# A change to a kernel

A Trainium2 kernel in raw Bass. Each change is traced through the code before it is run; then its result is given, and at the end why.

## The inputs

From the reference program:

~~~python
D_MODEL = 1024
BATCH = 1
SEQ = 256
DEPTH = 1
N_META = 16
D_MIX = 2 * D_MODEL
SSD_HEAD_DIM = 64
SSD_HEADS = 24
D_SSD = SSD_HEADS * SSD_HEAD_DIM
SSD_GROUPS = 4
SSD_STATE = 128
SSD_CONV = 4
SSD_CHUNK = 128
D_XBC = D_SSD + 2 * SSD_GROUPS * SSD_STATE
D_SC = D_MIX - D_SSD
SC_CONV = 3
D_IN = D_SSD + D_XBC + SSD_HEADS + 3 * D_SC
PEER_HEADS = 8
PEER_KEYS = 128
PEER_EXPERTS = PEER_KEYS * PEER_KEYS
PEER_TOPK = 16
PEER_QDIM = 256
PEER_HALF = PEER_QDIM // 2
PEER_BLOCK = 512
EPS = 1e-6
DEPTH_2 = 2
N_A_LAYERS = DEPTH_2 // 2
N_B_LAYERS = DEPTH_2 - N_A_LAYERS
HG_EXPAND = 128
HG_HEADS = D_MODEL // HG_EXPAND
HG_DV = D_MODEL // HG_HEADS
HG_CHUNK = 32
ATT_HEAD_DIM = 64
ATT_Q_HEADS = D_MODEL // ATT_HEAD_DIM
ATT_KV_HEADS = 2
ATT_GROUP = ATT_Q_HEADS // ATT_KV_HEADS
WINDOW = 128
D_FF = 2816
CONV_WIDTH = 3
F32 = jnp.float32
_drawn_inputs = setup_inputs
def setup_inputs(seed=0):
    out = dict(first_inputs(seed))
    for name, value in second_inputs(seed + 1).items():
        if name != "x":
            out[name + "_2"] = value
    return out
def setup_inputs(seed=0):
    import zlib
    import numpy as np
    out = dict(_drawn_inputs(seed))
    spreads = {}
    factors = {'hg_norm_2': 3.036,
     'hg_lb_logits_2': 7.027,
     'hg_out_norm_2': 5.064,
     'kv_norm_2': 8.0,
     'attn_norm_2': 8.0,
     'attn_sinks_2': 83.793,
     'ffn_norm_2': 2.838,
     'ffn_conv_b_2': 4.368,
     'final_norm_2': 22.842}
    for name, (base, spread) in spreads.items():
        noise = np.random.default_rng([zlib.crc32(name.encode()), seed]).standard_normal(out[name].shape)
        drawn = base * np.exp(spread * noise) if base else spread * noise
        out[name] = __import__('jax').numpy.asarray(drawn.astype(out[name].dtype))
    for name, factor in factors.items():
        out[name] = (out[name] * factor).astype(out[name].dtype)
    return out
~~~

## The kernel

This version passes the check below. Parts that the changes do not touch are left out, as marked.

~~~python
from contextlib import ExitStack
import numpy as np
import concourse.bass as bass
from concourse import mybir
F32 = mybir.dt.float32
F32R = mybir.dt.float32r
U32 = mybir.dt.uint32
BF16 = mybir.dt.bfloat16
ACT = mybir.ActivationFunctionType
ALU = mybir.AluOpType
AX = mybir.AxisListType
P = 128
D = 1024
KT = D // P
SEQ = 256
TT = SEQ // P
META = 16
TM = META + SEQ
EPS = 1e-6
HEADS, HP, GROUPS, NST = 24, 64, 4, 128
# ... lines 21 to 26 left out
PH, TOPK = 8, 16
KEYS = 128
HG_H = 8
FF_T = 22
# ... lines 31 to 37 left out
N_WQ = N_WOUT + 16
N_U = N_WQ + 16
N_V = N_U + KEYS
N_HG = N_V + KEYS
N_HGO = N_HG + 32
# ... lines 43 to 47 left out
RING = 4
AHEAD = 3
# ... lines 50 to 62 left out
class Chain:
    def __init__(self, eng, sem):
        self.eng, self.sem, self.n, self.dyn = eng, sem, 0, 0
    def inc(self, ins):
        self.n += 1
        ins.then_inc(self.sem, 1)
    def wait(self):
        self.eng.wait_ge(self.sem, self.dyn + self.n)
    def link(self, ins):
        self.inc(ins)
        self.wait()
def steps(eng, count, unroll, body, chain=None, per=0):
# ... lines 75 to 93 left out
def build(nc, t):
    ctx = ExitStack()
    with ctx:
        def sb(name, width, dt=F32):
            return ctx.enter_context(nc.sbuf_tensor(name, [P, width], dt))
        def sem(name):
            return ctx.enter_context(nc.semaphore(name))
# ... lines 101 to 108 stand in the diff
        vec = sb("vec", NVEC)
        ident = sb("ident", P)
        iota = sb("iota", P)
        tiny = sb("tiny", 64)
        arena = sb("arena", 32768)
        bank = [ctx.enter_context(nc.psum_tensor(f"bank{i}", [P, 512], F32)) for i in range(8)]
        def V(name, i=0, n=1):
            o = VEC[name][0]
            if isinstance(i, int):
                return vec[:, o + i:o + i + n]
            return vec[:, bass.ds(i + o, n)]
# ... lines 120 to 128 left out
        hi_ready = sem("hi_ready")
        lo_ready = sem("lo_ready")
        slabs_done = sem("slabs_done")
        bank_done = sem("bank_done")
        up_evac = sem("up_evac")
# ... lines 134 to 136 left out
        y_hi = sem("y_hi")
        y_lo = sem("y_lo")
# ... lines 139 to 146 left out
        nt_done, tr_done, nhi_done, nlo_done = (sem(n) for n in ("nt_done", "tr_done", "nhi_done", "nlo_done"))
        h_done = sem("h_done")
        out_done = sem("out_done")
        S = {}
        def s(name):
            if name not in S:
                S[name] = sem(name)
            return S[name]
        block = ctx.enter_context(nc.Block())
        def slot(n0, r):
            return (n0 + r) % RING
        def at(n0, i, r, U):
            return n0 + r + i * U
# ... lines 160 to 189 left out
        def up(pe, n0, u0, i, r, U, T, t0=0, Tall=SEQ, uU=None, between=None, x_ready=None):
            n, u = at(n0, i, r, U), at(u0, i, r, U if uU is None else uU)
            q, b = slot(n0, r), (u0 + r) % 2
            pe.wait_ge(lo_ready, n + 1)
            pe.wait_ge(up_evac, u + 1)
            for k in range(KT):
                w = slice(q * 1024 + k * P, q * 1024 + (k + 1) * P)
                x = slice(k * Tall + t0, k * Tall + t0 + T)
                if x_ready is not None:
                    pe.wait_ge(nlo_done, x_ready + k + 1)
                nc.tensor.matmul(bank[b][:, 0:T], whi[:, w], xhi[:, x], start=k == 0, stop=False)
                nc.tensor.matmul(bank[b][:, 0:T], whi[:, w], xlo[:, x], start=False, stop=False)
                last = nc.tensor.matmul(bank[b][:, 0:T], wlo[:, w], xhi[:, x], start=False,
# ... lines 203 to 208 stand in the diff
            q, b = slot(n0, r), (u0 + r) % 2
            pe.wait_ge(lo_ready, n + 1)
            pe.wait_ge(up_evac, u + 1)
            for tt in range(TT):
# ... lines 213 to 220 left out
        def up_wide(pe, n0, k, bank_free=None):
# ... lines 222 to 239 left out
        def down(pe, n0, d0, i, r, U, dU=None, dr=None, first=False):
            dU, dr = (U if dU is None else dU), (r if dr is None else dr)
            n, d = at(n0, i, r, U), at(d0, i, dr, dU)
            q, yq = slot(n0, r), (d0 + dr) % 2
            pe.wait_ge(lo_ready, n + 1)
            pe.wait_ge(y_lo, d + 1)
            for tt in range(TT):
                y = slice(yq * SEQ + tt * P, yq * SEQ + (tt + 1) * P)
                for nh in range(2):
                    last = down_half(bank[4 + 2 * tt + nh][:, :], y, nh, q, first)
            last.then_inc(slabs_done, 1)
# ... lines 251 to 271 left out
        D_V = 16
        D_HGO = D_V + KEYS
# ... lines 274 to 345 left out
        def turn_dve(dve, a, row=None):
            def add(b):
# ... lines 348 to 419 left out
        TURN_BANK = ((2, 0), (3, 0), (4, 0), (4, 1), (5, 0), (5, 1), (6, 0), (6, 1))
        def turned(j):
            b, half = TURN_BANK[j]
# ... lines 423 to 439 left out
        def lo_base(a, again=0):
            return KT + KT * a + (KT if a > T_ATT else 0) + KT * again
        def turn_hi(act, a, gain, again=0):
            for j in range(KT):
                b = TURN_BANK[j][0] - 2
                act.wait_ge(tr_done, KT + 5 * a + b + 1)
                ins = nc.scalar.activation(xhi[:, j * SEQ:(j + 1) * SEQ], turned(j), ACT.Copy, scale=V(gain, j))
# ... lines 447 to 467 left out
        def col(ap, i, r, U, width=SEQ):
# ... lines 469 to 478 left out
        DTR, DTA, DTE, DTT, AT, ACS, DST = (c(TM) for _ in range(7))
# ... lines 480 to 497 left out
        CHUNK = (slice(0, META), slice(META, META + P), slice(META + P, TM))
        CW = (META, P, P)
# ... lines 500 to 579 left out
            def step(i, r):
                split_hi(act, 2 + AHEAD, i, r, 4)
                first(2, i, r)
                silu(1, i, r)
# ... lines 584 to 627 left out
                ins = nc.vector.tensor_tensor_scan(ACS[a, CHUNK[c]], V("one")[a, :].to_broadcast([HEADS, CW[c]]),
                                                   AT[a, CHUNK[c]], 0.0, ALU.mult, ALU.add)
# ... lines 630 to 781 left out
            nc.tensor.matmul(bank[7][:, 0:HEADS], V("one")[a, :].to_broadcast([HEADS, P]), LDG[a, :],
                             start=True, stop=True).then_inc(s("elb_mm"), 1)
# ... lines 784 to 915 left out
        def gate(pool, m):
# ... lines 917 to 933 left out
        def down_act(act, n0, d0, count, src):
            y_act(act, n0, d0, 0, 0, 4, col(src, 0, 0, 4), 2)
            def step(i, r):
                y_act(act, n0 + 1, d0 + 1, i, r, 4, col(src, i, r + 1, 4), 2)
                split_hi(act, n0 + AHEAD, i, r, 4)
            steps(act, count - 1, 4, step)
        def down_dve(dve, n0, d0, count, src):
            y_dve(dve, d0, 0, 0, 4, col(src, 0, 0, 4))
            def step(i, r):
                y_dve(dve, d0 + 1, i, r, 4, col(src, i, r + 1, 4))
                split_lo(dve, n0 + AHEAD, i, r, 4)
# ... lines 945 to 977 left out
        def dve_wout(dve):
            def normed(k):
                y = YS[:, k * SEQ:(k + 1) * SEQ]
                g = k // GT
                nc.vector.scalar_tensor_tensor(out=y, in0=y, scalar=V("ssd_norm", k),
                                               in1=bank[2 + g // 2][:, (g % 2) * SEQ:(g % 2 + 1) * SEQ],
                                               op0=ALU.mult, op1=ALU.mult).then_inc(s("y_normed"), 1)
# ... lines 985 to 1006 left out
        QT = c(2 * PH * SEQ)
        KEY = c(2 * PH * KEYS)
        SC = c(TT * 2 * PH * KEYS)
# ... lines 1010 to 1023 stand in the diff
        G = arena
        HR = h[:, 0:4 * SEQ]
        I1T, I2T = h[:, 4 * SEQ:5 * SEQ], h[:, 5 * SEQ:6 * SEQ]
# ... lines 1027 to 1039 stand in the diff
            turn_pe(pe, T_WQ)
            up(pe, N_WQ, U_WQ, 0, 0, 4, SEQ, x_ready=lo_base(T_WQ))
            steps(pe, 15, 4, lambda i, r: up(pe, N_WQ + 1, U_WQ + 1, i, r, 4, SEQ))
            pe.wait_ge(s("keys_in"), 16)
            pe.wait_ge(up_evac, U_U + 2)
# ... lines 1045 to 1075 left out
            def step(i, r):
                up(pe, N_U + E1, U_U + E1, i, r, 4, SEQ, between=lambda: pair(i, r, 0))
                pair(i, r, 1)
# ... lines 1079 to 1081 left out
        def act_peer(act, chain):
# ... lines 1083 to 1096 left out
            act.wait_ge(s("h_spilled"), 16)
            def gelu(n0, u0, i, r):
                act.wait_ge(slabs_done, at(n0, i, r, 4) + 1 + RING)
                k = at(n0 - N_U, i, r, 4)
                q = (n0 - N_U + r) % 4
                act.wait_ge(spill_sem(q), rounds(n0 - N_U, i, r, 4) * 16 + 16)
                nc.scalar.activation(HR[:, q * SEQ:(q + 1) * SEQ], bank[(u0 + r) % 2][:, 0:SEQ], ACT.Gelu)\
                    .then_inc(up_evac, 1)
# ... lines 1105 to 1114 stand in the diff
            act.wait_ge(s("h_spilled"), 16)
            nc.scalar.activation(GT_COLS, bank[5][:, 0:SEQ], ACT.Copy).then_inc(s("gate_cols"), 1)
            for k in range(COLS_AT, E1):
                split_hi(act, N_U + k + AHEAD, 0, 0, 4)
                gelu(N_U + k, U_U + k, 0, 0)
            act.wait_ge(s("cols"), 1)
            def g_out(i, r):
# ... lines 1122 to 1147 left out
        def dve_peer(dve, chain):
# ... lines 1149 to 1152 left out
            def half(tt, hs):
                k = tt * 2 * PH + hs
                dve.wait_ge(s("scores_in"), tt * 4 + hs // 4 + 1)
                src = SC[:, k * KEYS:(k + 1) * KEYS]
                lo, hi = slice(k * 16, k * 16 + 8), slice(k * 16 + 8, k * 16 + 16)
                best16(src, SC2, V16[:, lo], V16[:, hi], I16[:, lo], I16[:, hi])
# ... lines 1159 to 1166 left out
            def pairs(tt, hd):
                a = (tt * 2 * PH + 2 * hd) * TOPK
                grid = CAND.rearrange("p (a b) -> p a b", b=TOPK)
                chain.link(nc.vector.tensor_tensor(
                    grid, V16[:, a:a + TOPK].unsqueeze(2).to_broadcast([P, TOPK, TOPK]),
                    V16[:, a + TOPK:a + 2 * TOPK].unsqueeze(1).to_broadcast([P, TOPK, TOPK]), ALU.add))
                k = (tt * PH + hd) * TOPK
                best16(CAND, CAND2, BEST[:, k:k + 8], BEST[:, k + 8:k + 16], POS[:, k:k + 8], POS[:, k + 8:k + 16])
            def places(tt):
                pos = POS[:, tt * NHK:(tt + 1) * NHK].bitcast(U32)
                ab = AB[:, 2 * tt * NHK:(2 * tt + 2) * NHK].bitcast(U32)
# ... lines 1178 to 1201 stand in the diff
                                        b[:, :, 0:1].to_broadcast([P, TT * PH, TOPK]), ALU.subtract)\
# ... lines 1203 to 1211 stand in the diff
                chain.link(nc.vector.tensor_reduce(GSUM, g3, AX.X, ALU.add))
# ... lines 1213 to 1235 stand in the diff
                c1 = lambda ap: ap[:, n:n + 1] if isinstance(n, int) else ap[:, bass.ds(n, 1)]
                nc.vector.tensor_scalar(HOT1[:, y % 2 * P:(y % 2 + 1) * P], iota[:, :], c1(I1T), c1(GT_COLS),
                                        ALU.is_equal, ALU.mult).then_inc(s("hot_a"), 1)
# ... lines 1239 to 1245 left out
            def step(i, r):
                one_token(i, r, 0)
                one_token(i, r, 1)
                split_lo(dve, N_U + E1 + AHEAD, i, r, 4)
                one_token(i, r, 2)
                one_token(i, r, 3)
                four_tokens(1, i, r)
# ... lines 1253 to 1283 left out
            split_lo(dve, N_V + KEYS - 2 + AHEAD, 0, 0, 4)
        def pool_peer(pool, chain):
# ... lines 1286 to 1309 stand in the diff
        def sp_peer_loads(sp):
# ... lines 1311 to 1369 left out
        FG, QQ, KK, CUM, VT, GS = (c(HG_H * SEQ) for _ in range(6))
        QK = [c(HG_H * SEQ), c(HG_H * SEQ)]
# ... lines 1372 to 1377 left out
        OSS, OMS, ORT, ORS = (c(16) for _ in range(4))
        ONC = c(1)
# ... lines 1380 to 1386 stand in the diff
        def pe_hgrn(pe):
            turn_pe(pe, T_HG)
            up(pe, N_HG, U_HG, 0, 0, 4, SEQ, x_ready=lo_base(T_HG))
# ... lines 1390 to 1428 left out
            def read_out(half):
                for tt in range(TT):
                    for hd in range(4 * half, 4 * half + 4):
# ... lines 1432 to 1435 left out
                        else:
                            nc.tensor.matmul(o, CR[:, hd * P:(hd + 1) * P], v(0), start=True, stop=False)
# ... lines 1438 to 1465 stand in the diff
            turn_act(act, T_HG)
            turn_hi(act, T_HG, "hg_norm")
            split_hi(act, N_HG - 1 + AHEAD, 0, 0, 4)
# ... lines 1469 to 1479 left out
            for j in range(8):
# ... lines 1481 to 1488 left out
                if j >= 4:
                    act.wait_ge(slabs_done, N_HG + 8 + j + 1 + RING)
                    nc.scalar.activation(QQ[:, j * SEQ:(j + 1) * SEQ], bank[(U_HG + j) % 2][:, 0:SEQ], ACT.Silu)\
                        .then_inc(up_evac, 1)
                if j == 5:
                    nc.scalar.activation(QQ[:, 0:4 * SEQ], QQ[:, 0:4 * SEQ], ACT.Silu).then_inc(s("q_silu"), 1)
            def split(k):
                split_hi(act, N_HG + 16 + k + AHEAD, 0, 0, 4)
            def level_exp(x):
                m = span_of(x)
                act.wait_ge(s("dcum"), 2 * x + 2)
# ... lines 1500 to 1525 stand in the diff
                    act.wait_ge(s("o_mm"), 2 * half + tt + 1)
                    nc.scalar.activation(OSQ[:, b * 512:(b + 1) * 512], bank[4 + b][:, :], ACT.Square)\
                        .then_inc(s("o_sq"), 1)
# ... lines 1529 to 1546 stand in the diff
        def dve_hgrn(dve, chain):
# ... lines 1548 to 1569 left out
            def residual(tt):
                q = slice(tt * D, (tt + 1) * D)
                nc.vector.tensor_scalar(h[:, q], UT[:, q], TRS[:, tt:tt + 1], None, ALU.mult).then_inc(s("x2"), 1)
            for j in range(8):
                split_lo(dve, N_HG + j + AHEAD, 0, 0, 4)
                if j == 1:
                    dve.wait_ge(s("x2_rt"), 2)
                    chain.link(nc.vector.reciprocal(TRS, TR1))
                if j in (1, 2):
                    residual(j - 1)
# ... lines 1580 to 1587 stand in the diff
                    dve.wait_ge(slabs_done, N_HG + 8 + j + 1 + RING)
                    nc.vector.tensor_copy(QQ[:, j * SEQ:(j + 1) * SEQ], bank[(U_HG + j) % 2][:, 0:SEQ])\
                        .then_inc(up_evac, 1)
# ... lines 1591 to 1594 left out
                        nc.vector.tensor_tensor_scan(CUM[:, q], V("one").to_broadcast([P, SEQ]), FG[:, q], 0.0,
                                                     ALU.mult, ALU.add).then_inc(s("cum"), 1)
            dve.wait_ge(s("onr_tr"), 1)
            nc.vector.tensor_copy(ONC, bank[7][:, 0:1]).then_inc(s("onc"), 1)
            def split(k):
                split_lo(dve, N_HG + 16 + k + AHEAD, 0, 0, 4)
            def q_side(x):
                m = span_of(x)
                dve.wait_ge(s("e_q"), x + 1)
                e = QK[x % 2].rearrange("p (b w) -> p b w", w=2 * m)
                q3 = QQ.rearrange("p (b w) -> p b w", w=2 * m)
                nc.vector.tensor_tensor(e[:, :, m:2 * m], e[:, :, m:2 * m], q3[:, :, m:2 * m], ALU.mult)\
                    .then_inc(s("qk_q"), 1)
            def take(x):
                at = PLACE_OF[x]
# ... lines 1610 to 1623 left out
            dve.wait_ge(up_evac, U_HG + 16 + 2)
            dve.wait_ge(s("q_silu"), 1)
            dve.wait_ge(s("scores_zero"), 1)
            dve.wait_ge(s("masks"), 16)
# ... lines 1628 to 1644 stand in the diff
                    dve.wait_ge(s("o_sq"), 2 * half + tt + 1)
                    nc.vector.tensor_reduce(OSS[:, 4 * b:4 * b + 4],
                                            OSQ[:, b * 512:(b + 1) * 512].rearrange("p (h d) -> p h d", d=P),
                                            AX.X, ALU.add).then_inc(s("o_ss"), 1)
# ... lines 1649 to 1668 stand in the diff
                nc.vector.scalar_tensor_tensor(out=ylo[:, yq * SEQ:(yq + 1) * SEQ], in0=turned_y(j), scalar=ONC,
                                               in1=yhi[:, yq * SEQ:(yq + 1) * SEQ].bitcast(F32), op0=ALU.mult,
# ... lines 1671 to 1679 stand in the diff
        def pool_hgrn(pool, chain):
            pool.wait_ge(y_new, KEYS)
            pool.dma_start(GROW, t["final_norm"]).then_inc(s("last_row"), 16)
# ... lines 1683 to 1712 stand in the diff
                body(n0 + 2 + 3 * (r + z), u0 + 2 + 2 * (r + z), d0 + 1 + r + z, i, 1 + r + z)
            return step
# ... lines 1715 to 1731 stand in the diff
            cb = XBC_T + FF_T * f
# ... lines 1733 to 1735 left out
            def body(n, u, d, i, j, first=False):
                x = d - d0 + i * 4
                b = (d - d0) % 2
# ... lines 1739 to 1754 stand in the diff
                    act.wait_ge(slabs_done, n + i * 12 + RING)
                yq = d % 2
                nc.scalar.activation(yhi[:, yq * SEQ:(yq + 1) * SEQ], YB[:, b * SEQ:(b + 1) * SEQ], ACT.Copy)\
# ... lines 1758 to 1760 left out
        def dve_ffn(dve, f, chain):
            n0, u0, d0, a = FFN[f]
# ... lines 1763 to 1766 left out
            def body(n, u, d, i, j, first=False):
# ... lines 1768 to 1788 stand in the diff
                dve.wait_ge(y_hi, d + i * 4 + 1)
                nc.vector.tensor_tensor(ylo[:, yq * SEQ:(yq + 1) * SEQ], y,
                                        yhi[:, yq * SEQ:(yq + 1) * SEQ].bitcast(F32), ALU.subtract)\
                    .then_inc(y_lo, 1)
# ... lines 1793 to 2131 left out
~~~

## The check

Each version is built for the chip and then run in the instruction-level simulator with its race detector on. The run must end, and the outputs must be finite and agree with the reference within bounds. A version can fail by a data race, a semaphore race, a deadlock, NaN or inf, wrong values, a read of memory that it has not written, or a refusal by the build. The simulator fills memory that was never written with NaN and refuses most reads of bytes that still belong to an earlier tile.

## Change 1, to the kernel above

~~~diff
--- before.py
+++ after.py
@@ -101,8 +101,8 @@
         raw = sb("raw", RING * 1024)
         whi = sb("whi", RING * 1024, F32R)
         wlo = sb("wlo", RING * 1024, F32R)
-        xhi = sb("xhi", KT * TM, F32R)
-        xlo = sb("xlo", KT * TM, F32R)
+        x2 = sb("x2", 2 * KT * TM, F32R)
+        xhi, xlo = x2[:, 0:KT * TM], x2[:, KT * TM:2 * KT * TM]
         yhi = sb("yhi", 2 * SEQ, F32R)
         ylo = sb("ylo", 2 * SEQ, F32R)
         h = sb("h", TT * D)
@@ -203,6 +203,23 @@
                                         stop=k == KT - 1)
                 if between and k == KT // 2 - 1:
                     between()
+            last.then_inc(slabs_done, 1)
+        def up_halves(pe, n0, u0, i, r, U, uU=None, x_ready=None):
+            n, u = at(n0, i, r, U), at(u0, i, r, U if uU is None else uU)
+            q, b = slot(n0, r), (u0 + r) % 2
+            pe.wait_ge(hi_ready, n + 1)
+            pe.wait_ge(up_evac, u + 1)
+            for k in range(KT):
+                w = slice(q * 1024 + k * P, q * 1024 + (k + 1) * P)
+                both = x2[:, :].rearrange("p (s c) -> p s c", s=2)[:, :, k * SEQ:(k + 1) * SEQ]
+                if x_ready is not None:
+                    pe.wait_ge(nlo_done, x_ready + k + 1)
+                nc.tensor.matmul(bank[b][:, :], whi[:, w], both, start=k == 0, stop=k == KT - 1)
+            pe.wait_ge(lo_ready, n + 1)
+            for k in range(KT):
+                w = slice(q * 1024 + k * P, q * 1024 + (k + 1) * P)
+                last = nc.tensor.matmul(bank[b][:, SEQ:2 * SEQ], wlo[:, w], xhi[:, k * SEQ:(k + 1) * SEQ],
+                                        start=False, stop=k == KT - 1, skip_group_check=True)
             last.then_inc(slabs_done, 1)
         def up_tokens(pe, n0, u0, i, r, U):
             n, u = at(n0, i, r, U), at(u0, i, r, U)
@@ -1010,14 +1027,15 @@
         SC2 = c(KEYS)
         V16 = c(TT * 2 * PH * TOPK)
         I16 = c(TT * 2 * PH * TOPK)
-        I16F = c(TT * 2 * PH * TOPK)
+        LISTS = c(TT * PH * TOPK).bitcast(BF16)
         CAND = c(TOPK * TOPK)
         CAND2 = c(TOPK * TOPK)
         BEST = c(TT * PH * TOPK)
         POS = c(TT * PH * TOPK)
         AB = c(TT * 2 * PH * TOPK)
-        ABF = c(TT * 2 * PH * TOPK)
-        EQ = c(TT * 2 * PH * TOPK * TOPK)
+        PLACE = c(TT * PH * TOPK).bitcast(BF16)
+        SIXTEEN = c(PH * TOPK * TOPK // 2).bitcast(BF16)
+        EQ = c(TT * PH * TOPK * TOPK).bitcast(BF16)
         II = c(TT * 2 * PH * TOPK)
         GATE = c(TT * PH * TOPK)
         GSUM = c(TT * PH)
@@ -1027,13 +1045,13 @@
         GT_COLS = h[:, 6 * SEQ:7 * SEQ]
         PRD = h[:, 4 * SEQ:6 * SEQ]
         E1 = 64
-        COLS_AT = E1 - 1
+        COLS_AT = E1 - 4
         TPS = SEQ // (KEYS - E1)
         HOT1 = h[:, 7 * SEQ:8 * SEQ]
         HOT2 = (ylo, yhi)
         NHK = PH * TOPK
         def pool_splits(k):
-            return k % 2 == 1 and (k < 24 or 30 <= k < 50)
+            return k % 2 == 1 and k < 58
         def spill_sem(q):
             return s(f"act_moved{q}")
         def pe_peer(pe):
@@ -1105,10 +1123,11 @@
             def step1(i, r):
                 split_hi(act, N_U + AHEAD, i, r, 4)
                 gelu(N_U, U_U, i, r)
-            steps(act, E1 - 8, 4, step1)
-            act.wait_ge(s("gate_x"), 1)
-            nc.scalar.activation(GATE, GATE, ACT.Exp).then_inc(s("gate_e"), 1)
-            for k in range(E1 - 8, COLS_AT):
+            steps(act, E1 - 12, 4, step1)
+            for k in range(E1 - 12, COLS_AT):
+                if k == E1 - 10:
+                    act.wait_ge(s("gate_x"), 1)
+                    nc.scalar.activation(GATE, GATE, ACT.Exp).then_inc(s("gate_e"), 1)
                 split_hi(act, N_U + k + AHEAD, 0, 0, 4)
                 gelu(N_U + k, U_U + k, 0, 0)
             act.wait_ge(s("cols_tr"), 1)
@@ -1178,24 +1197,36 @@
                 chain.inc(nc.vector.tensor_scalar(ab[:, 0:NHK], pos, 4, None, ALU.logical_shift_right))
                 chain.link(nc.vector.tensor_scalar(ab[:, NHK:2 * NHK], pos, 15, None, ALU.bitwise_and))
                 q = slice(2 * tt * NHK, (2 * tt + 2) * NHK)
-                chain.inc(nc.vector.tensor_copy(ABF[:, q], ab))
-                nc.vector.tensor_copy(I16F[:, q], I16[:, q].bitcast(U32)).then_inc(s("places"), 1)
-                chain.wait()
+                chain.link(nc.vector.tensor_copy(
+                    PLACE[:, q].rearrange("p (s k h) -> p s k h", s=2, k=TOPK),
+                    ab.rearrange("p (s h k) -> p s k h", s=2, h=PH)))
+                chain.link(nc.vector.tensor_copy(
+                    LISTS[:, q].rearrange("p (s a h) -> p s a h", s=2, a=TOPK),
+                    I16[:, q].bitcast(U32).rearrange("p (h s a) -> p s a h", s=2, h=PH)))
+            def eq(tt, side):
+                k = 2 * tt + side
+                return EQ[:, k * NHK * TOPK:(k + 1) * NHK * TOPK]
             def one_hots(tt, side):
                 k = 2 * tt + side
-                nc.vector.tensor_tensor(
-                    EQ[:, k * NHK * TOPK:(k + 1) * NHK * TOPK].rearrange("p (n a) -> p n a", a=TOPK),
-                    iota[:, 0:TOPK].unsqueeze(1).to_broadcast([P, NHK, TOPK]),
-                    ABF[:, k * NHK:(k + 1) * NHK].unsqueeze(2).to_broadcast([P, NHK, TOPK]), ALU.is_equal)\
-                    .then_inc(s("places"), 1)
-            def numbers(tt, sides=(0, 1)):
-                for side in sides:
-                    k = 2 * tt + side
-                    dve.wait_ge(s("picked"), k + 1)
-                    chain.link(nc.vector.tensor_reduce(
-                        II[:, k * NHK:(k + 1) * NHK],
-                        EQ[:, k * NHK * TOPK:(k + 1) * NHK * TOPK].rearrange("p (n a) -> p n a", a=TOPK),
-                        AX.X, ALU.add))
+                chain.link(nc.vector.tensor_tensor(
+                    eq(tt, side).rearrange("p (a n) -> p a n", a=TOPK),
+                    PLACE[:, k * NHK:(k + 1) * NHK].unsqueeze(1).to_broadcast([P, TOPK, NHK]),
+                    SIXTEEN.rearrange("p (a n) -> p a n", a=TOPK), ALU.is_equal))
+            def picked(tt, side):
+                k = 2 * tt + side
+                e4 = eq(tt, side).rearrange("p (a k h) -> p a k h", a=TOPK, k=TOPK)
+                chain.link(nc.vector.tensor_tensor(
+                    e4, e4, LISTS[:, k * NHK:(k + 1) * NHK].rearrange("p (a h) -> p a h", a=TOPK).unsqueeze(2)
+                    .to_broadcast([P, TOPK, TOPK, PH]), ALU.mult))
+            def numbers(tt, side):
+                e = eq(tt, side)
+                for w in (8 * NHK, 4 * NHK, 2 * NHK):
+                    chain.link(nc.vector.tensor_tensor(e[:, 0:w], e[:, 0:w], e[:, w:2 * w], ALU.add))
+                k = 2 * tt + side
+                chain.link(nc.vector.tensor_tensor(
+                    II[:, k * NHK:(k + 1) * NHK].rearrange("p (h k) -> p k h", h=PH),
+                    e[:, 0:NHK].rearrange("p (k h) -> p k h", k=TOPK),
+                    e[:, NHK:2 * NHK].rearrange("p (k h) -> p k h", k=TOPK), ALU.add))
             def gate_x():
                 b = BEST.rearrange("p (h k) -> p h k", k=TOPK)
                 nc.vector.tensor_tensor(GATE.rearrange("p (h k) -> p h k", k=TOPK), b,
@@ -1203,9 +1234,13 @@
                     .then_inc(s("gate_x"), 1)
             units = []
             for tt in range(TT):
-                units += [lambda tt=tt, hs=hs: half(tt, hs) for hs in range(2 * PH)]
-                units += [lambda tt=tt, hd=hd: pairs(tt, hd) for hd in range(PH)]
-                units += [lambda tt=tt: places(tt), lambda tt=tt: one_hots(tt, 0), lambda tt=tt: one_hots(tt, 1)]
+                units += [(1.5, lambda tt=tt, hs=hs: half(tt, hs)) for hs in range(2 * PH)]
+                units += [(2.7, lambda tt=tt, hd=hd: pairs(tt, hd)) for hd in range(PH)]
+                if tt:
+                    units += [(0.5, gate_x)]
+                units += [(1.4, lambda tt=tt: places(tt))]
+                units += [(us, lambda tt=tt, side=side, step=step: step(tt, side))
+                          for side in range(2) for us, step in ((1.3, one_hots), (1.3, picked), (2.1, numbers))]
             def gates():
                 dve.wait_ge(s("gate_e"), 1)
                 g3 = GATE.rearrange("p (h k) -> p h k", k=TOPK)
@@ -1213,23 +1248,29 @@
                 chain.link(nc.vector.reciprocal(GSUM, GSUM))
                 nc.vector.tensor_tensor(g3, g3, GSUM.unsqueeze(2).to_broadcast([P, TT * PH, TOPK]), ALU.mult)\
                     .then_inc(s("gates"), 1)
-            units.insert(len(units) - 2, gate_x)
-            units.insert(len(units) - 1, lambda: numbers(0, (0,)))
-            units.append(lambda: numbers(0, (1,)))
-            units += [lambda: numbers(1, (0,)), lambda: numbers(1, (1,)), gates]
+            def columns():
+                dve.wait_ge(s("cols_tr"), 1)
+                dve.wait_ge(s("h_spilled"), 16)
+                chain.link(nc.vector.tensor_copy(h[:, 4 * SEQ:6 * SEQ], bank[4][:, :]))
+                dve.wait_ge(s("gate_cols"), 1)
+                chain.link(nc.vector.memset(SC2[:, 0:1], 0.0))
+                nc.vector.memset(SC2[:, 0:1], 0.0).then_inc(s("cols"), 1)
+            dve.wait_ge(s("sixteen"), TOPK)
+            spent, nxt = 0.0, 0
             for k in range(E1):
                 if not pool_splits(k):
                     if k and pool_splits(k - 1):
                         dve.wait_ge(lo_ready, N_U + k + AHEAD)
                     split_lo(dve, N_U + k + AHEAD, 0, 0, 4)
-                if k < len(units):
-                    units[k]()
-            dve.wait_ge(s("cols_tr"), 1)
-            dve.wait_ge(s("h_spilled"), 16)
-            chain.link(nc.vector.tensor_copy(h[:, 4 * SEQ:6 * SEQ], bank[4][:, :]))
-            dve.wait_ge(s("gate_cols"), 1)
-            chain.link(nc.vector.memset(SC2[:, 0:1], 0.0))
-            nc.vector.memset(SC2[:, 0:1], 0.0).then_inc(s("cols"), 1)
+                spent = max(spent, 2.75 * (k - 1)) + (0.0 if pool_splits(k) else 1.25)
+                while nxt < len(units) and (spent + units[nxt][0] <= 2.75 * (k + 1) or k == E1 - 2):
+                    spent += units[nxt][0]
+                    units[nxt][1]()
+                    nxt += 1
+                if k == E1 - 8:
+                    gates()
+                if k == COLS_AT + 1:
+                    columns()
             def one_token(i, r, y):
                 n = i * (4 * TPS) + r * TPS + y
                 dve.wait_ge(s("hot_free"), n - 2 + 1 + TPS)
@@ -1286,24 +1327,16 @@
             pool.wait_ge(s("y_sq"), GROUPS)
             pool.wait_ge(y_lo, 16)
             pool.dma_start(KEY, t["keys"]).then_inc(s("keys_in"), 16)
-            for tt in range(TT):
-                for k in ((range(24), range(24, 50))[tt]):
-                    if pool_splits(k):
-                        n = N_U + k + AHEAD
-                        pool.wait_ge(lo_ready, n)
-                        pool.wait_ge(hi_ready, n + 1)
-                        q = slice(slot(n, 0) * 1024, (slot(n, 0) + 1) * 1024)
-                        nc.gpsimd.tensor_tensor(wlo[:, q], raw[:, q], whi[:, q].bitcast(F32), ALU.subtract)\
-                            .then_inc(lo_ready, 1)
-                pool.wait_ge(s("places"), 3 * (tt + 1))
-                for side in range(2):
-                    k = 2 * tt + side
-                    eq = EQ[:, k * NHK * TOPK:(k + 1) * NHK * TOPK]
-                    lists = I16F[:, 2 * tt * NHK:(2 * tt + 2) * NHK]\
-                        .rearrange("p (h s a) -> p h s a", s=2, a=TOPK)[:, :, side, :]
-                    e4 = eq.rearrange("p (h k a) -> p h k a", k=TOPK, a=TOPK)
-                    nc.gpsimd.tensor_tensor(e4, e4, lists.unsqueeze(2).to_broadcast([P, PH, TOPK, TOPK]),
-                                            ALU.mult).then_inc(s("picked"), 1)
+            for a in range(TOPK):
+                nc.gpsimd.memset(SIXTEEN[:, a * NHK:(a + 1) * NHK], float(a)).then_inc(s("sixteen"), 1)
+            for k in range(E1):
+                if pool_splits(k):
+                    n = N_U + k + AHEAD
+                    pool.wait_ge(lo_ready, n)
+                    pool.wait_ge(hi_ready, n + 1)
+                    q = slice(slot(n, 0) * 1024, (slot(n, 0) + 1) * 1024)
+                    nc.gpsimd.tensor_tensor(wlo[:, q], raw[:, q], whi[:, q].bitcast(F32), ALU.subtract)\
+                        .then_inc(lo_ready, 1)
             pool.wait_ge(y_new, 13 * D // SEQ)
             pool.dma_start(H_OLD, t["h_spill"]).then_inc(s("h_back"), 16)
             pool.dma_start(G_FINAL, t["g_final"]).then_inc(s("row_in"), 16)
@@ -1380,7 +1413,7 @@
         CKN = c(HG_H * SEQ)
         OO, OSQ = QK[0], QK[1]
         LEVEL_ORDER = (8, 0, 1, 2, 3, 4, 5, 6, 7)
-        AFTER = {8: (2,), 0: (3, 4), 1: (5,), 2: (6, 7), 3: (8,), 4: (9, 10), 5: (11,), 6: (12, 13), 7: (14, 15)}
+        AFTER = {8: (2,), 0: (3,), 1: (4, 5), 2: (6, 7), 3: (8, 9), 4: (10,), 5: (11, 12), 6: (), 7: (13,)}
         PLACE_OF = {x: at for at, x in enumerate(LEVEL_ORDER)}
         def span_of(x):
             return ((P,) + LEVELS[:-1])[x]
@@ -1438,28 +1471,45 @@
                             last = nc.tensor.matmul(o, PP[:, hd * SEQ + P:(hd + 1) * SEQ], v(1),
                                                     start=False, stop=True)
                     last.then_inc(s("o_mm"), 1)
+            def wide_last(nh):
+                for z in range(2):
+                    n = N_HG + 16 + 14 + z
+                    q = slot(n, 0)
+                    if nh == 0:
+                        pe.wait_ge(lo_ready, n + 1)
+                    w = slice(q * 1024 + nh * 512, q * 1024 + (nh + 1) * 512)
+                    for tt in range(TT):
+                        x = slice((6 + z) * SEQ + tt * P, (6 + z) * SEQ + (tt + 1) * P)
+                        o = bank[2 * tt + nh][:, :]
+                        nc.tensor.matmul(o, xhi[:, x], whi[:, w], start=False, stop=False)
+                        nc.tensor.matmul(o, xhi[:, x], wlo[:, w], start=False, stop=False)
+                        last = nc.tensor.matmul(o, xlo[:, x], whi[:, w], start=False, stop=z == 1)
+                        if nh and tt:
+                            last.then_inc(slabs_done, 1)
+                        elif z:
+                            last.then_inc(s("gate_mm"), 1)
             def turned_out(half):
-                pe.wait_ge(s("o_gated"), 8 * half + 8)
+                pe.wait_ge(s("o_gated"), 2 * half + 2)
                 for j in range(4):
                     for tt in range(TT):
                         c = tt * D + (4 * half + j) * P
-                        last = nc.tensor.transpose(bank[j][:, half * SEQ + tt * P:half * SEQ + (tt + 1) * P],
+                        last = nc.tensor.transpose(turned_y(4 * half + j)[:, tt * P:(tt + 1) * P],
                                                    OO[:, c:c + P], ident[:, :])
-                    last.then_inc(s("o_tr"), 1)
+                    if j % 2:
+                        last.then_inc(s("o_tr"), 1)
             read_out(0)
             read_out(1)
-            pe.wait_ge(s("g_out"), 4)
+            wide_last(0)
+            wide_last(1)
             turned_out(0)
             down(pe, N_HGO, D_HGO, 0, 0, 4, first=True)
             down(pe, N_HGO + 1, D_HGO + 1, 0, 0, 4)
-            down(pe, N_HGO + 2, D_HGO + 2, 0, 0, 4)
-            pe.wait_ge(y_lo, D_HGO + 4)
             turned_out(1)
-            for j in (3, 4, 5):
+            for j in (2, 3, 4, 5):
                 down(pe, N_HGO + j, D_HGO + j, 0, 0, 4)
             down_last(pe, N_HGO + 6, D_HGO + 6)
         def turned_y(j):
-            return bank[j % 4][:, j // 4 * SEQ:(j // 4 + 1) * SEQ]
+            return bank[j // 4 + 2 * (j % 4 // 2)][:, (j % 2) * SEQ:(j % 2 + 1) * SEQ]
         def halves(ap, half):
             return ap.rearrange("p (t a h) -> p a t h", t=TT, a=2)[:, half]
         def act_hgrn(act, chain):
@@ -1500,26 +1550,6 @@
                 e = QK[x % 2].rearrange("p (b w) -> p b w", w=2 * m)
                 nc.scalar.activation(e[:, :, m:2 * m], e[:, :, m:2 * m], ACT.Exp).then_inc(s("e_q"), 1)
                 nc.scalar.activation(e[:, :, 0:m], e[:, :, 0:m], ACT.Exp, scale=-1.0).then_inc(s("e_k"), 1)
-            level_exp(0)
-            split(0)
-            level_exp(1)
-            for k in (1, 2, 3):
-                split(k)
-            for x in range(2, 8):
-                level_exp(x)
-                for k in AFTER[x - 2]:
-                    split(k + 1)
-                    if k == 7:
-                        act.wait_ge(slabs_done, N_HG + 16 + 8 + RING)
-                        for b in range(4):
-                            nc.scalar.activation(VT[:, b * 512:(b + 1) * 512], bank[b][:, :], ACT.Copy)\
-                                .then_inc(s("v_out"), 1)
-            for k in (12, 13, 14):
-                split(k + 1)
-            nc.scalar.activation(tiny[:, 29:30], V("one"), ACT.Silu)
-            act.wait_ge(slabs_done, N_HG + 32 + RING)
-            for b in (0, 2, 1, 3):
-                nc.scalar.activation(GS[:, b * 512:(b + 1) * 512], bank[b][:, :], ACT.Silu).then_inc(s("g_out"), 1)
             def squares(half):
                 for tt in range(TT):
                     b = 2 * tt + half
@@ -1529,18 +1559,46 @@
             def roots(half):
                 act.wait_ge(s("o_ms"), half + 1)
                 nc.scalar.activation(halves(ORT, half), halves(OMS, half), ACT.Sqrt).then_inc(s("o_rt"), 1)
+            def gates(half):
+                for tt in range(TT):
+                    b = 2 * tt + half
+                    if half and tt:
+                        act.wait_ge(slabs_done, N_HG + 32 + RING)
+                    else:
+                        act.wait_ge(s("gate_mm"), 2 * half + tt + 1)
+                    nc.scalar.activation(GS[:, b * 512:(b + 1) * 512], bank[b][:, :], ACT.Silu)\
+                        .then_inc(s("g_out"), 1)
             def y(j):
-                act.wait_ge(s("o_tr"), j + 1)
+                act.wait_ge(s("o_tr"), j // 2 + 1)
                 act.wait_ge(slabs_done, N_HGO + j - 2 + 1 + RING)
                 yq = (D_HGO + j) % 2
                 nc.scalar.activation(yhi[:, yq * SEQ:(yq + 1) * SEQ], turned_y(j), ACT.Copy, scale=ONC)\
                     .then_inc(y_hi, 1)
+            level_exp(0)
+            split(0)
+            split(1)
+            level_exp(1)
+            for x in LEVEL_ORDER:
+                for k in AFTER[x]:
+                    if k == 8:
+                        act.wait_ge(slabs_done, N_HG + 16 + 8 + RING)
+                        for b in range(4):
+                            nc.scalar.activation(VT[:, b * 512:(b + 1) * 512], bank[b][:, :], ACT.Copy)\
+                                .then_inc(s("v_out"), 1)
+                    split(k)
+                if x + 2 < 8:
+                    level_exp(x + 2)
+            split(14)
+            nc.scalar.activation(tiny[:, 28:29], V("one"), ACT.Sqrt)
             squares(0)
-            nc.scalar.activation(tiny[:, 28:29], V("one"), ACT.Sqrt)
             squares(1)
             roots(0)
             roots(1)
+            nc.scalar.activation(tiny[:, 29:30], V("one"), ACT.Silu)
+            gates(0)
+            split(15)
             y(0)
+            gates(1)
             for j in range(7):
                 y(j + 1)
                 split_hi(act, N_HGO + j + AHEAD, 0, 0, 4)
@@ -1580,8 +1638,26 @@
                 if j:
                     forget(j - 1)
             forget(7)
+            def differences(x):
+                m = span_of(x)
+                if x >= 2:
+                    dve.wait_ge(s("level_mm"), 16 * (PLACE_OF[x - 2] + 1))
+                e = QK[x % 2].rearrange("p (b w) -> p b w", w=2 * m)
+                c3 = CUM.rearrange("p (b w) -> p b w", w=2 * m)
+                k3 = CKN.rearrange("p (b w) -> p b w", w=2 * m)
+                ref = c3[:, :, m - 1:m].to_broadcast([P, HG_H * SEQ // (2 * m), m])
+                nc.vector.tensor_tensor(e[:, :, m:2 * m], c3[:, :, m:2 * m], ref, ALU.subtract)\
+                    .then_inc(s("dcum"), 1)
+                nc.vector.tensor_tensor(e[:, :, 0:m], k3[:, :, 0:m], ref, ALU.subtract).then_inc(s("dcum"), 1)
             for j in range(8):
                 split_lo(dve, N_HG + 8 + j + AHEAD, 0, 0, 4)
+                if j == 4:
+                    dve.wait_ge(s("logk"), 1)
+                    dve.wait_ge(s("cum"), 8)
+                    nc.vector.tensor_tensor(CKN, CUM, CKN, ALU.subtract).then_inc(s("ckn"), 1)
+                if j in (5, 6):
+                    dve.wait_ge(s("ckn"), 1)
+                    differences(j - 5)
                 if j < 4:
                     if j == 0:
                         dve.wait_ge(up_evac, U_HG + 8 + 2)
@@ -1628,17 +1704,17 @@
             split(0)
             q_side(0)
             split(1)
-            split(2)
-            take(8)
-            q_side(1)
-            split(3)
-            for x in range(8):
+            for x in LEVEL_ORDER:
+                if AFTER[x]:
+                    split(AFTER[x][0])
                 take(x)
-                for k in AFTER[x]:
-                    if k < 15:
-                        split(k + 1)
+                if x < 7:
+                    q_side(x + 1)
                 if x + 2 < 8:
-                    q_side(x + 2)
+                    differences(x + 2)
+                for k in AFTER[x][1:]:
+                    split(k)
+            split(14)
             def sums(half):
                 for tt in range(TT):
                     b = 2 * tt + half
@@ -1649,20 +1725,24 @@
                 dve.wait_ge(s("o_ss"), 2 * half + 2)
                 nc.vector.tensor_scalar(halves(OMS, half), halves(OSS, half), 1.0 / P, EPS, ALU.mult, ALU.add)\
                     .then_inc(s("o_ms"), 1)
-            def gated(half):
+            def normed(half):
                 dve.wait_ge(s("o_rt"), half + 1)
                 chain.link(nc.vector.reciprocal(halves(ORS, half), halves(ORT, half)))
                 for tt in range(TT):
                     b = 2 * tt + half
-                    if half == 0:
-                        dve.wait_ge(s("g_out"), tt + 1)
-                    else:
-                        dve.wait_ge(s("g_out"), 4)
-                    for hd in range(4):
-                        q = slice(b * 512 + hd * P, b * 512 + (hd + 1) * P)
-                        nc.vector.scalar_tensor_tensor(out=OO[:, q], in0=bank[4 + b][:, hd * P:(hd + 1) * P],
-                                                       scalar=ORS[:, 4 * b + hd:4 * b + hd + 1], in1=GS[:, q],
-                                                       op0=ALU.mult, op1=ALU.mult).then_inc(s("o_gated"), 1)
+                    q = slice(b * 512, (b + 1) * 512)
+                    nc.vector.tensor_tensor(
+                        OO[:, q].rearrange("p (h d) -> p h d", d=P),
+                        bank[4 + b][:, :].rearrange("p (h d) -> p h d", d=P),
+                        ORS[:, 4 * b:4 * b + 4].unsqueeze(2).to_broadcast([P, 4, P]), ALU.mult)\
+                        .then_inc(s("o_norm"), 1)
+            def gated(half):
+                for tt in range(TT):
+                    b = 2 * tt + half
+                    q = slice(b * 512, (b + 1) * 512)
+                    dve.wait_ge(s("o_norm"), 2 * half + tt + 1)
+                    dve.wait_ge(s("g_out"), 2 * half + tt + 1)
+                    nc.vector.tensor_tensor(OO[:, q], OO[:, q], GS[:, q], ALU.mult).then_inc(s("o_gated"), 1)
             def y(j):
                 dve.wait_ge(y_hi, D_HGO + j + 1)
                 yq = (D_HGO + j) % 2
@@ -1671,9 +1751,12 @@
                                                op1=ALU.subtract).then_inc(y_lo, 1)
             sums(0)
             sums(1)
+            normed(0)
+            normed(1)
             gated(0)
+            split(15)
+            y(0)
             gated(1)
-            y(0)
             for j in range(7):
                 y(j + 1)
                 split_lo(dve, N_HGO + j + AHEAD, 0, 0, 4)
@@ -1683,30 +1766,12 @@
             pool.dma_start(MASK, t["tables"][:, TAB_LEVEL:TAB_LEVEL + len(LEVELS) * P]).then_inc(s("masks"), 16)
             pool.dma_start(ONR, t["hg_out_norm"]).then_inc(s("onr_in"), 16)
             nc.gpsimd.memset(PP, 0.0).then_inc(s("scores_zero"), 1)
-            pool.wait_ge(s("logk"), 1)
-            for hd in range(HG_H):
-                q = slice(hd * SEQ, (hd + 1) * SEQ)
-                pool.wait_ge(s("cum"), hd + 1)
-                nc.gpsimd.tensor_tensor(CKN[:, q], CUM[:, q], CKN[:, q], ALU.subtract).then_inc(s("ckn"), 1)
-            pool.wait_ge(s("ckn"), 8)
-            def differences(x):
-                m = span_of(x)
-                if x >= 2:
-                    pool.wait_ge(s("level_mm"), 16 * (PLACE_OF[x - 2] + 1))
-                e = QK[x % 2].rearrange("p (b w) -> p b w", w=2 * m)
-                c3 = CUM.rearrange("p (b w) -> p b w", w=2 * m)
-                k3 = CKN.rearrange("p (b w) -> p b w", w=2 * m)
-                ref = c3[:, :, m - 1:m].to_broadcast([P, HG_H * SEQ // (2 * m), m])
-                nc.gpsimd.tensor_tensor(e[:, :, m:2 * m], c3[:, :, m:2 * m], ref, ALU.subtract)\
-                    .then_inc(s("dcum"), 1)
-                nc.gpsimd.tensor_tensor(e[:, :, 0:m], k3[:, :, 0:m], ref, ALU.subtract).then_inc(s("dcum"), 1)
-            for x in range(8):
-                differences(x)
         FFN = ((N_FF0, U_FF0, D_FF0, T_FF0), (N_FF1, U_FF1, D_FF1, T_FF1))
         c = Carve(B0)
         CVF = c(2 * SEQ)
         SG = c(2 * SEQ)
         YB = c(2 * SEQ)
+        GB = c(2 * SEQ)
         def ffn_steps(f, body, z=0):
             n0, u0, d0 = FFN[f][:3]
             def step(i, r):
@@ -1715,17 +1780,17 @@
         def pe_ffn(pe, f):
             n0, u0, d0, a = FFN[f]
             turn_pe(pe, a)
-            up(pe, n0, u0, 0, 0, 12, SEQ, x_ready=lo_base(a))
-            up(pe, n0 + 1, u0 + 1, 0, 0, 12, SEQ)
+            up_halves(pe, n0, u0, 0, 0, 12, x_ready=lo_base(a))
+            up_halves(pe, n0 + 1, u0 + 1, 0, 0, 12)
             def body(n, u, d, i, j, first=False):
-                up(pe, n, u, i, 0, 12, SEQ, uU=8)
-                up(pe, n + 1, u + 1, i, 0, 12, SEQ, uU=8)
+                up_halves(pe, n, u, i, 0, 12, uU=8)
+                up_halves(pe, n + 1, u + 1, i, 0, 12, uU=8)
                 down(pe, n + 2, d - 1, i, 0, 12, dU=4, first=first)
             body(n0 + 2, u0 + 2, d0 + 1, 0, 1, True)
             steps(pe, FF_T - 3, 4, ffn_steps(f, body, 1))
             n, u = n0 + 3 * FF_T - 4, u0 + 2 * FF_T - 2
-            up(pe, n, u, 0, 0, 4, SEQ)
-            up(pe, n + 1, u + 1, 0, 0, 4, SEQ)
+            up_halves(pe, n, u, 0, 0, 4)
+            up_halves(pe, n + 1, u + 1, 0, 0, 4)
             down_last(pe, n + 2, d0 + FF_T - 2)
         def act_ffn(act, f):
             n0, u0, d0, a = FFN[f]
@@ -1739,16 +1804,22 @@
                 split_hi(act, n + AHEAD, i, 0, 12)
                 act.wait_ge(slabs_done, n + i * 12 + 1 + RING)
                 act.wait_ge(silu_done, cb + x + 1)
-                nc.scalar.activation(CVF[:, b * SEQ:(b + 1) * SEQ], bank[u % 2][:, 0:SEQ], ACT.Identity,
+                nc.scalar.activation(GB[:, b * SEQ:(b + 1) * SEQ], bank[u % 2][:, SEQ:2 * SEQ], ACT.Copy)\
+                    .then_inc(s("gate_half"), 1)
+                act.wait_ge(s("gate_sum"), FF_T * f + x + 1)
+                nc.scalar.activation(CVF[:, b * SEQ:(b + 1) * SEQ], GB[:, b * SEQ:(b + 1) * SEQ], ACT.Identity,
                                      scale=V(f"fconv_w{f}", x * 3 + 2), bias=V(f"fconv_b{f}", x))\
                     .then_inc(conv_begun, 1)
                 split_hi(act, n + 1 + AHEAD, i, 0, 12)
-                act.wait_ge(up_evac, u + i * 8 + 1 + 2)
+                act.wait_ge(slabs_done, n + i * 12 + 2 + RING)
+                nc.scalar.activation(YB[:, b * SEQ:(b + 1) * SEQ], bank[(u + 1) % 2][:, SEQ:2 * SEQ], ACT.Copy)\
+                    .then_inc(s("val_half"), 1)
+                act.wait_ge(s("conv_done"), FF_T * f + x + 1)
                 nc.scalar.activation(SG[:, b * SEQ:(b + 1) * SEQ], CVF[:, b * SEQ:(b + 1) * SEQ], ACT.Silu)\
                     .then_inc(silu_done, 1)
                 if not first:
                     split_hi(act, n + 2 + AHEAD, i, 0, 12)
-                act.wait_ge(up_evac, u + i * 8 + 2 + 2)
+                act.wait_ge(s("y_gate"), FF_T * f + x + 1)
                 if first:
                     act.wait_ge(slabs_done, n0)
                 else:
@@ -1768,21 +1839,27 @@
                 x = d - d0 + i * 4
                 b = (d - d0) % 2
                 split_lo(dve, n + AHEAD, i, 0, 12)
+                gate = GB[:, b * SEQ:(b + 1) * SEQ]
+                dve.wait_ge(s("gate_half"), FF_T * f + x + 1)
+                nc.vector.tensor_tensor(gate, gate, bank[u % 2][:, 0:SEQ], ALU.add).then_inc(s("gate_sum"), 1)
+                dve.wait_ge(s("gate_sum"), FF_T * f + x + 1)
+                dve.sem_inc(up_evac, 1)
                 dve.wait_ge(conv_begun, cb + x + 1)
                 for sh in (1, 2):
                     ins = nc.vector.scalar_tensor_tensor(
-                        out=CVF[:, b * SEQ + sh:(b + 1) * SEQ], in0=bank[u % 2][:, 0:SEQ - sh],
+                        out=CVF[:, b * SEQ + sh:(b + 1) * SEQ], in0=GB[:, b * SEQ:(b + 1) * SEQ - sh],
                         scalar=V(f"fconv_w{f}", x * 3 + 2 - sh), in1=CVF[:, b * SEQ + sh:(b + 1) * SEQ],
                         op0=ALU.mult, op1=ALU.add)
                     if sh == 1:
                         chain.link(ins)
-                ins.then_inc(up_evac, 1)
+                ins.then_inc(s("conv_done"), 1)
                 split_lo(dve, n + 1 + AHEAD, i, 0, 12)
-                dve.wait_ge(slabs_done, n + i * 12 + 2 + RING)
+                y = YB[:, b * SEQ:(b + 1) * SEQ]
+                dve.wait_ge(s("val_half"), FF_T * f + x + 1)
+                nc.vector.tensor_tensor(y, y, bank[(u + 1) % 2][:, 0:SEQ], ALU.add).then_inc(up_evac, 1)
+                dve.wait_ge(up_evac, u + i * 8 + 2 + 2)
                 dve.wait_ge(silu_done, cb + x + 1 + 2)
-                y = YB[:, b * SEQ:(b + 1) * SEQ]
-                nc.vector.tensor_tensor(y, SG[:, b * SEQ:(b + 1) * SEQ], bank[(u + 1) % 2][:, 0:SEQ],
-                                        ALU.mult).then_inc(up_evac, 1)
+                nc.vector.tensor_tensor(y, y, SG[:, b * SEQ:(b + 1) * SEQ], ALU.mult).then_inc(s("y_gate"), 1)
                 if not first:
                     split_lo(dve, n + 2 + AHEAD, i, 0, 12)
                 yq = d % 2
~~~

### Trace

1. Inventory, in diff order.
- `xhi` and `xlo` become halves of one tensor `x2`.
- `up_halves` is new: 512 columns of `bank[b]`, waits on `hi_ready`, `lo_ready`, `up_evac`, `nlo_done`.
- Peer carve: `LISTS`, `PLACE`, `SIXTEEN` and `EQ` become BF16; `I16F` and `ABF` go.
- `COLS_AT` goes 63 to 60; `pool_splits` becomes odd k below 58.
- ACT peer: the loop is shortened, the gate Exp moves to k=54.
- DVE peer: the expert-number work is rewritten, units are scheduled by cost, `gates` runs at k=56 and `columns` at k=61.
- Pool peer: the `places` and `picked` work goes; 16 memsets increment `sixteen`.
- HGRN: `AFTER` changes, `wide_last` is new, `turned_y` is remapped, `differences` and `CKN` move to DVE, `normed` is split from `gated`.
- FFN: `GB` is new, with semaphores `gate_half`, `gate_sum`, `conv_done`, `val_half`, `y_gate`.

2. Are the operands of `up_halves` legal and right? `x2` has 2·8·272 = 4352 columns. The view takes columns k·256 to (k+1)·256 of both 2176-column halves, 512 moving columns in all, which fits the limit and one bank. At k=0 `start` clears the bank. Columns 0:256 gather whi·xhi. Columns 256:512 gather whi·xlo, then wlo·xhi with `start=False`. Their sum is the three products of `up`. The PSUM page of the Trainium skill says a matmul without the first flag adds where the bit is set, and it is set for all 512 columns. The numbers agree.

3. Peer sizes. `LISTS` is 256 words = 512 BF16 = 2·2·128. `PLACE` is the same. `SIXTEEN` is 1024 words = 2048 = 16·128. `EQ` is 4096 words = 8192 = 4·2048. The carve shrinks overall.

4. Are the layouts consistent? `ab` is (s h k) and becomes (s k h). `I16` is (h s a) and becomes (s a h). `eq` is (a, n=(k h)), compared with a constant a per block of 128. `picked` multiplies by LISTS (a h), broadcast over k. `numbers` folds w=1024, 512, 256, then adds 128+128 into `II` as (h k). Each sum has one nonzero term, at most 127, exact in BF16. Every link is waited on by `chain.link`, so no DVE read is stale.

5. Could `SIXTEEN` be unwritten or overwritten? Sixteen memsets give `sixteen`=16, and DVE waits for `TOPK` before the loop. Pool memsets after `y_sq` and `y_lo` 16, the waits that also admit the keys DMA. `SIXTEEN` starts 13440 words into the printed part of the carve. The earlier owner of those bytes is in lines left out, so this remains a modest risk.

6. Can `gates` run before the numbers are finished? Unit costs: tt=0 gives 24+21.6+1.4+9.4 = 56.4, tt=1 gives 56.9, total 113.3. DVE splits through k=53 number 27, or 33.75. The sum 147.05 is at most 2.75·54 = 148.5, so the last unit is out by k=53. The `max` with 2.75(k−1) never lifts `spent` while units remain, since the gap left is below one unit of 2.7. So `gates` at k=56 follows every `numbers`.

7. Does the exponential deadlock? `gate_x` follows 102.5 of units including itself, plus 31.25 of splits: 133.75 against 134.75 at k=48. ACT waits for it at k=54, having made hi slabs through N_U+56. DVE at k=48 needs only slab N_U+51. At k=56 DVE waits for `gate_e`, which ACT has given before split 57. This wait can be met.

8. `columns` at k=61: DVE first needs hi slab N_U+64. ACT makes it at its k=61, after `cols_tr` and `gate_cols`. The transposes on PE need `gates`, given at 56. The PE loop that uses `COLS_AT` is left out. In the printed lines no cycle forms.

9. Alternating splits: Pool at k=1 waits for `lo_ready` N_U+4, DVE's k=0 result; DVE at k=2 waits for N_U+5. At k=57 Pool is last, and DVE at k=58 waits for N_U+61. The increments stay in order.

10. HGRN on DVE, loop of eight: at j=4 `cum` 8 is needed. The scans sit in the branch for j=3, and the count of eight is the one Pool used; the inner range is left out. DVE has then split slab N_HG+15, the last slab any ACT trip of that loop evacuates, so `logk` cannot depend on DVE going further. `CKN` is waited on by `ckn` 1.

11. Level order by hand. Split(k) needs wide k−1 done; wide k needs split(k−3).
- Level 8: split 2, take 8.
- Level 0: split 3 needs wide 2, after level 8; then `q_side(1)`, and `differences(2)` waits for `level_mm` 32.
- Level 1: ACT split 5 needs wide 4, after level 1, whose `q_side(1)` is already out.
- Level 3: split 8 waits for wide 7, placed after level 2; split 9 for wide 8.
- Level 5: splits 11 and 12, then `level_exp(7)`.
- Level 7: split 13 needs wide 12. Split 14 then needs wide 13, after level 7.
No trip waits on its own successor, taking PE to walk `AFTER` as ACT and DVE do.

12. `wide_last`: nh=0 gives `gate_mm` 1 and 2 on banks 0 and 2. nh=1 gives slab 30 done, then `gate_mm` 3 on bank 1, then slab 31 done on bank 3. ACT waits for 1, 2, 3 and `N_HG+32+RING`, and PE has left each bank when it is read. `split(15)` needs slab 30, supplied with no need of `y(0)`.

13. Could transposes hit gate data? Half 0 goes to banks 0 and 2, after `o_gated` 2, hence `g_out` 2. ACT `gates(1)` reads banks 1 and 3. Half 1 goes to banks 1 and 3 after `o_gated` 4. `o_tr` counts pairs, and `y(j)` waits for j//2+1, so PE has moved to another bank.

14. Does the first `down` overwrite banks 5 and 7 before `normed(1)` reads them? It waits for `y_lo` D_HGO+1. `y(0)` follows `normed(1)` on DVE, a strict FIFO engine, and `down` starts after its completion.

15. FFN buffers. Gate: ACT copies the upper half, DVE waits for `gate_half`, adds the lower, waits for `gate_sum`, then `sem_inc(up_evac)`. That is a sequencer increment, but the wait before it proves completion. Value: `val_half`, add with `up_evac`, then its wait. Each add has one PSUM input.

16. Reuse at x: `GB` and `CVF` are freed by ACT's wait on `conv_done` x−1. `SG` is freed by `y_gate` x−1. `YB` is now written by ACT; is DVE's `ylo` read of x−2 finished? ACT has waited for slab n+1, which PE finishes after down(d−2), which waited for that `y_lo`. The chain closes.

17. Names: whether `GB` or strings such as `conv_done` occur in lines left out, or semaphores run short, cannot be seen.

18. Weighing: no printed line leads to a failure. The riskiest new access is ACT's write of `YB` against the `ylo` read two trips back, closed by `pe.wait_ge(y_lo, d + 1)` and `act.wait_ge(slabs_done, n + i * 12 + 2 + RING)`. What is left is the early `SIXTEEN` memset and names out of sight. The forecast is a pass.

Verdict before the run: it passes the check (chance of passing: 77 in 100).

### Result

The version failed with a data race.

~~~text
PsumBankConflict: PSUM bank conflict (core 0): DVE READ(bank0) and the earlier Activation READ(bank0) both use PSUM bank 0, partitions 0-31, and nothing orders them: the earlier instruction is Activation instruction #935 and engine DVE is only synchronized with Activation instructions through #932.
Prior Instruction I-6669 : ACT Activation wait:S[slabs_done]>=369 out=[dt.float32r@yhi_set+256:[[512, 128], [1, 256]]] in=[dt.float32@bank0_set+256:[[512, 128], [1, 256]], 0, dt.float32@arena_set+27888:[[32768, 128], [1, 1]], 0] func=ActivationFunctionType.Copy  update:S[y_hi]++1
Current Instruction I-9674 : DVE TensorScalarPtr wait:S[y_hi]>=145 out=[dt.float32r@ylo_set:[[512, 128], [1, 256]]] in=[dt.float32@bank0_set:[[512, 128], [1, 256]], dt.float32@arena_set+27888:[[32768, 128], [1, 1]], dt.float32@yhi_set:[[512, 128], [1, 256]]] op0=AluOpType.mult reverse0=False op1=AluOpType.subtract reverse1=False apply_transpose=False is_tensor_scalar_addr=False is_scalar_tensor_tensor=True is_tensor_tensor_scan=False negate_second_output=False  update:S[y_lo]++1
~~~

## Trying a fix

DVE's read of `bank0` at column 0, waiting for `y_hi` 145, is `y(0)`. The earlier ACT read at `bank0_set+256`, instruction #935, waiting for `slabs_done` 369, is `y(1)`. The change's `turned_y` puts j=0 and j=1 in one bank, where `bank[j % 4]` kept them apart. DVE waits only for ACT's `y(0)`, #932; `gates(1)` is #933 and #934, and `y(1)` waits for slab N_HGO-1, which precedes DVE's `y(0)`. Every pair (2m, 2m+1) has this slip. Neighbours need different banks, while each half stays in its two freed banks. j and j+2 may share one: `y(j+2)` waits for `down` j, hence `y_lo` of j. Readers must then also wait for all four transposes. Making ACT wait for `y_lo` would instead serialise the two engines.

~~~diff
--- before.py
+++ after.py
@@ -1510,5 +1510,5 @@
             down_last(pe, N_HGO + 6, D_HGO + 6)
         def turned_y(j):
-            return bank[j // 4 + 2 * (j % 4 // 2)][:, (j % 2) * SEQ:(j % 2 + 1) * SEQ]
+            return bank[j // 4 + 2 * (j % 2)][:, (j % 4 // 2) * SEQ:(j % 4 // 2 + 1) * SEQ]
         def halves(ap, half):
             return ap.rearrange("p (t a h) -> p a t h", t=TT, a=2)[:, half]
@@ -1570,5 +1570,5 @@
                         .then_inc(s("g_out"), 1)
             def y(j):
-                act.wait_ge(s("o_tr"), j // 2 + 1)
+                act.wait_ge(s("o_tr"), 2 * (j // 4) + 2)
                 act.wait_ge(slabs_done, N_HGO + j - 2 + 1 + RING)
                 yq = (D_HGO + j) % 2
~~~

Neighbouring j now alternate between banks 0 and 2, then 1 and 3, so ACT's `y(j+1)` leaves DVE's bank. The later `o_tr` counts, 2 and 4, keep reads off banks that PE still writes. PE issues the four transposes of a half without further waits, so no cycle appears. The remaining risk is a fault hidden behind this one, in the rewritten FFN or in the placement of `GB` against lines left out; the printed FFN waits close by hand. Chance of passing: 72 in 100.

The patched version passed the check.

The pass confirms the cure: neighbouring tiles no longer share a bank. It was not run on a chip. "Readers must then also wait for all four transposes" is too strong, and "four" counts tiles: a half has eight transposes, two for each tile. A reader needs only the two tiles of its own bank. In PE's order this spares a reader of bank 0 or 1 the last tile alone, and `o_tr` has no count between the third tile and the fourth, so 2 or 4 is the first count that covers it. "would instead serialise the two engines" also overstates: only odd `y` calls would need that wait.

## Why change 1 failed

The PSUM page of the Trainium skill gives the rule: two engines may not use one bank and quadrant at once, two reads of disjoint columns included; it raises `PSUM_COLLISION` and can return wrong data. A chip would be harmed when the reads overlap. Before the change, tiles sharing a bank were four apart, and `pe.wait_ge(y_lo, D_HGO + 4)` held the second half's transposes until DVE had finished the first.

The trace in hindsight. Step 13 stopped short. It asked only "Could transposes hit gate data?" and ended at `o_tr`, showing that PE had left the bank. It never asked whether ACT and DVE, both only reading disjoint columns of one bank, need an order between them.

Writing the two engines' `y` queues side by side, with the bank that `turned_y(j)` gives for each j, shows the overlap. Step 14 examined `y(0)` on DVE against banks 5 and 7, never against ACT's next `y`. Step 18 is false where it says that no printed line leads to a failure, since the remapped `turned_y` and both `y` functions are printed; it ranked the `YB` reuse as the riskiest access instead. The counts of steps 6, 7 and 12 hold on recount.

To carry over. When a change packs two PSUM tiles into one bank on the same quadrants, check that each engine's accesses to either tile are ordered with those of every other engine to either tile; here that meant ACT's read of tile j+1 and DVE's read of tile j. Disjoint columns and read against read do not excuse it.
